# A change to a kernel

A Trainium2 kernel in raw Bass. Each change is traced through the code before it is run; then its result is given, and at the end why.

## The inputs

From the reference program:

~~~python
D_MODEL = 1024
BATCH = 1
SEQ = 2048
DEPTH = 1
N_META = 16
RWKV_HEADS = 16
RWKV_HEAD_DIM = 64
RWKV_WIDTH = RWKV_HEADS * RWKV_HEAD_DIM
LORA_W = 64
LORA_A = 64
SB_HEADS = 16
SB_HEAD_DIM = 64
SB_WIDTH = SB_HEADS * SB_HEAD_DIM
SB_BLOCK = 128
N_BRANCH = 2
RWKV_SHIFT_COLS = 3 * RWKV_WIDTH + LORA_W + LORA_A
IN_SIZES = (RWKV_SHIFT_COLS, RWKV_WIDTH, SB_WIDTH, SB_WIDTH, SB_WIDTH, SB_WIDTH, N_BRANCH * D_MODEL)
IN_COLS = RWKV_SHIFT_COLS + RWKV_WIDTH + 4 * SB_WIDTH + N_BRANCH * D_MODEL
RMS_EPS = 1e-6
GN_EPS = 64e-5
L2_EPS = 1e-12
DECAY_SCALE = 0.6065306597126334
kernel_name = "hybrid_rwkv7_stickbreaking_gated_layer"
_drawn_inputs = setup_inputs
def setup_inputs(seed: int = 0) -> dict:
    key = jax.random.key(seed)
    ks = jax.random.split(key, 18)
    f32 = jnp.float32
    def nrm(k, shape, s):
        return jax.random.normal(k, shape, f32) * s
    return {
        "x": nrm(ks[0], (BATCH, SEQ, D_MODEL), 1.0),
        "meta_tokens": nrm(ks[1], (N_META, D_MODEL), 1.0),
        "pre_norm_g": 1.0 + nrm(ks[2], (DEPTH, D_MODEL), 0.05),
        "post_norm_g": 1.0 + nrm(ks[3], (DEPTH, D_MODEL), 0.05),
        "w_in": nrm(ks[4], (DEPTH, D_MODEL, IN_COLS), D_MODEL ** -0.5),
        "rwkv_mu": jax.random.uniform(ks[5], (DEPTH, RWKV_SHIFT_COLS), f32),
        "rwkv_w0": nrm(ks[6], (DEPTH, RWKV_WIDTH), 0.5),
        "rwkv_w_up": nrm(ks[7], (DEPTH, LORA_W, RWKV_WIDTH), 0.5 * LORA_W ** -0.5),
        "rwkv_a0": nrm(ks[8], (DEPTH, RWKV_WIDTH), 0.5),
        "rwkv_a_up": nrm(ks[9], (DEPTH, LORA_A, RWKV_WIDTH), 0.5 * LORA_A ** -0.5),
        "rwkv_k_k": 0.85 + nrm(ks[10], (DEPTH, RWKV_WIDTH), 0.05),
        "rwkv_k_a": 1.0 + nrm(ks[11], (DEPTH, RWKV_WIDTH), 0.05),
        "rwkv_r_k": nrm(ks[12], (DEPTH, RWKV_HEADS, RWKV_HEAD_DIM), 0.1),
        "rwkv_gn_g": 1.0 + nrm(ks[13], (DEPTH, RWKV_WIDTH), 0.05),
        "rwkv_gn_b": nrm(ks[14], (DEPTH, RWKV_WIDTH), 0.02),
        "w_proj_rwkv": nrm(ks[15], (DEPTH, RWKV_WIDTH, D_MODEL), RWKV_WIDTH ** -0.5),
        "w_proj_sb": nrm(ks[16], (DEPTH, SB_WIDTH, D_MODEL), SB_WIDTH ** -0.5),
        "w_out": nrm(ks[17], (DEPTH, D_MODEL, D_MODEL), D_MODEL ** -0.5),
    }
def setup_inputs(seed=0):
    import zlib
    import numpy as np
    out = dict(_drawn_inputs(seed))
    spreads = {}
    factors = {'rwkv_k_k': 7.411, 'rwkv_gn_b': 4.931}
    for name, (base, spread) in spreads.items():
        noise = np.random.default_rng([zlib.crc32(name.encode()), seed]).standard_normal(out[name].shape)
        drawn = base * np.exp(spread * noise) if base else spread * noise
        out[name] = __import__('jax').numpy.asarray(drawn.astype(out[name].dtype))
    for name, factor in factors.items():
        out[name] = (out[name] * factor).astype(out[name].dtype)
    return out
~~~

## The kernel

This version passes the check below. Parts that the changes do not touch are left out, as marked.

~~~python
from collections import namedtuple
from contextlib import ExitStack
import concourse.bass as bass
from concourse import mybir
ALU = mybir.AluOpType
ACT = mybir.ActivationFunctionType
F32 = mybir.dt.float32
F32R = mybir.dt.float32r
P = 128
D = 1024
SEQ = 2048
META = 16
HEADS = 16
DH = 64
PAIRS = HEADS // 2
KC = D // P
CHUNK = 64
# ... lines 18 to 28 left out
        self.name, self.tok0, self.size = name, tok0, size
# ... lines 30 to 42 left out
def project_phase(nc, sem, t, io, scratch, half):
    SG, RG, N, T0 = half.streams, half.real, half.size, half.tok0
    G, C0 = len(SG), half.tok0 // CHUNK
    NCG = N // CHUNK
# ... lines 47 to 63 left out
    with ExitStack() as ctx:
        sb = lambda name, shape, dt=F32: ctx.enter_context(nc.sbuf_tensor(f"{name}{half.name}", shape, dt))
# ... lines 66 to 74 left out
        keep, grow = sb("keep", [P, NCG, CHUNK + 1]), sb("grow", [P, NCG, CHUNK])
# ... lines 76 to 145 left out
        def _(sp):
# ... lines 147 to 151 left out
            def rows(k):
# ... lines 153 to 173 left out
            def load_x(n):
                row, m, at = tiles[n]
# ... lines 176 to 179 left out
                else:
                    sp.dma_start(x[n % 4], io["x"][row:row + P, :]).then_inc(x_in[n % 4], 16)
            def constant(name, src, done):
                dst = stage[0][:, 0:P] if name == "ones_sum" else t[name][:, :]
                sp.dma_start(dst, io[src]).then_inc(done, 16)
# ... lines 185 to 205 left out
            with sp.Fori(0, PAIRS) as k:
                for j in range(BLOCKS):
# ... lines 208 to 214 left out
                    if j == BKS:
                        store_staged(k, BQ, "q_hi", 0)
                        for g, (at, size) in enumerate(RG):
# ... lines 218 to 220 left out
                            sp.dma_start(scratch["q_lo"][rows(k), c:c + size], q_lo[g][:, 0:size].bitcast(F32)).then_inc(ql_sent, 16)
                    if j == BVS:
                        for g, (at, size) in enumerate(SG):
# ... lines 224 to 226 left out
                            sp.dma_start(scratch["k_hi"][rows(k), c], k_hi[:, at:at + size].bitcast(F32)).then_inc(kh_sent, 16)
                            parted_by(sp, k, AT[BKS] + g)
                            sp.sem_inc(sp_go, 1)
                            sp.dma_start(scratch["k_lo"][rows(k), c], k_lo[:, at:at + size].bitcast(F32)).then_inc(kl_sent, 16)
                    if j == BGR:
                        for g, (at, size) in enumerate(SG):
# ... lines 233 to 242 left out
                            dst = scratch["kb"][c:c + n, :, bass.ds(k, 1), :].rearrange("n p o c -> p n (o c)")
                            sp.dma_start(dst[DH:P, :, :], kb[DH:P, cs, :, :].rearrange("p n a c -> p n (a c)")).then_inc(kb_sent, 16)
                            sp.dma_start(dst[0:DH, :, 0:CHUNK], kb[0:DH, cs, 1, :]).then_inc(kb_sent, 16)
                            sp.dma_start(dst[0:DH, :, CHUNK:], kb[0:DH, cs, 0, :]).then_inc(kb_sent, 16)
# ... lines 247 to 264 left out
                    if j == BM1:
# ... lines 266 to 268 left out
                        sp.dma_start(scratch["v_edge"][e0:e0 + PAIRS, rows(k)], edge[:, :]).then_inc(edge_sent, 16)
# ... lines 270 to 292 left out
        def _(pe):
# ... lines 294 to 301 left out
            def logits(k, g, at, size):
                if g:
                    now(pe, sig_done, k, g - 1)
                else:
                    pe.wait_ge(up_in, 16 * k + 16)
                    pe.wait_ge(edge_out, k + 1)
                    past(pe, bonus_done, k, G - 1)
                    past(pe, vt_out, k, G - 1)
                pe.matmul(low_bank[:, 0:size], up[0:DH, :], lora[0:DH, at:at + size], start=True, stop=True)
                pe.matmul(up_bank[:, 0:size], up[DH:P, :], lora[DH:P, at:at + size], start=True, stop=True).then_inc(logits_pe, 1)
# ... lines 312 to 360 left out
            def turn(n):
                row, m, at = tiles[n]
                pe.wait_ge(normed, n + 1)
                for part in range(2):
# ... lines 365 to 367 left out
                    for c in range(4):
                        first = P * (4 * part + c)
# ... lines 370 to 422 left out
        def _(act):
# ... lines 424 to 449 left out
            def sigmoids(k, g, at, size):
# ... lines 451 to 454 left out
                act.activation(rate[:, at:at + size], up_bank[:, 0:size], ACT.Sigmoid, bias=col(A0)).then_inc(sig_done, 1)
            def decays(k, g, at, size):
                now(act, run_done, k, g)
                act.activation(keep[:, chunks(at, size), 1:], by_chunk(run, at, size), ACT.Exp, scale=-DECAY_SCALE)
                act.activation(grow[:, chunks(at, size), :], by_chunk(run, at, size), ACT.Exp, scale=DECAY_SCALE).then_inc(exp_done, 1)
            def squares(k, g, at, size):
                mixes(act, k, BK, g)
                act.activation(unit[:, at:at + size], mix[1][:, at:at + size], ACT.Square, scale=col(K_K)).then_inc(sq_done, 1)
# ... lines 463 to 472 left out
            def to_stage(k, j, g, size, func):
# ... lines 474 to 477 left out
                dst = stage[s][:, 0:size]
                act.activation(dst.bitcast(F32R) if j == BQ else dst, bank[slot(i)][:, 0:size], func).then_inc(staged, 1)
# ... lines 480 to 499 left out
            def square_sums(n):
                row, m, at = tiles[n]
# ... lines 502 to 508 left out
            def tile_high_part(n):
                row, m, at = tiles[n]
# ... lines 511 to 573 left out
        def _(dve):
# ... lines 575 to 580 left out
            def shift(count, x, b, src, at, size, out, scalar):
# ... lines 582 to 586 left out
                dve.scalar_tensor_tensor(out[:, at + z:at + size], dif[:, z:size], scalar, src[:, z:size], ALU.mult, ALU.add).then_inc(mixed, 1)
# ... lines 588 to 590 left out
            def running(k, g, at, size):
                now(dve, sig_done, k, g)
                w = run[:, at:at + size]
                dve.tensor_tensor_scan(w, t["restart"][:, 0:size], w, 0.0, ALU.mult, ALU.add).then_inc(run_done, 1)
            def receptance(k, g, at, size):
# ... lines 596 to 598 left out
                dve.tensor_tensor(ar[:, chunks(at, size), 1, :], by_chunk(mix[0], at, size),
                                  keep[:, chunks(at, size), 1:], ALU.mult).then_inc(r_done, 1)
# ... lines 601 to 604 left out
            def bonus_terms(k, g, at, size):
                now(dve, kfin_done, k, g)
                sent_all(dve, bg_sent, k, len(RG))
                dve.scalar_tensor_tensor(bonus[:, at:at + size], mix[0][:, at:at + size], col(R_K),
                                         gain[:, at:at + size], ALU.mult, ALU.mult).then_inc(rk_done, 1)
            def unit_keys(k, g, at, size):
# ... lines 611 to 613 left out
                dve.scalar_tensor_tensor(unit[:, at:at + size], mix[1][:, at:at + size], col(K_K),
                                         unit[:, at:at + size], ALU.mult, ALU.mult).then_inc(kk_done, 1)
            def operands(k, g, at, size):
                cs = chunks(at, size)
                now(dve, kk_done, k, g)
                dve.tensor_tensor(ar[:, cs, 0, :], by_chunk(unit, at, size), keep[:, cs, 0:CHUNK], ALU.mult).then_inc(a_done, 1)
# ... lines 620 to 623 left out
                dve.scalar_tensor_tensor(kb[:, cs, 1, :], by_chunk(rate, at, size), -1.0, grow[:, cs, :],
                                         ALU.mult, ALU.mult).then_inc(b_done, 1)
            def bonuses(k, g, at, size):
                now(dve, bonus_pe, k, g)
                mixes(dve, k, BV, g)
                dve.tensor_tensor(bonus[:, at:at + size], low_bank[:, 0:size], mix[2][:, at:at + size],
                                  ALU.mult).then_inc(bonus_done, 1)
# ... lines 631 to 644 left out
            def gates(k, g, at, size):
# ... lines 646 to 648 left out
                gate = stage[store_of(i)][:, 0:size]
                dve.scalar_tensor_tensor(bonus[:, at:at + size], bonus[:, at:at + size], col(GN_B), gate,
                                         ALU.add, ALU.mult).then_inc(bg_done, 1)
                dve.tensor_scalar(gate, gate, col(GN_G), None, ALU.mult).then_inc(gg_done, 1)
            def normalise(n):
                row, m, at = tiles[n]
# ... lines 655 to 657 left out
                dve.tensor_scalar(hn[n % 3][0:m, :], x[n % 4][0:m, :], rinv[0:m, n:n + 1], None, ALU.mult).then_inc(normed, 1)
            def apply_gain(n):
                row, m, at = tiles[n]
# ... lines 661 to 664 left out
                for part in range(2):
                    ks = slice(4 * part, 4 * part + 4)
                    dve.wait_ge(turned, 2 * n + part + 1)
                    dve.tensor_tensor(gained[n % 3][:, ks, 0:m], turn_bank[(2 * n + part) % 3][:, :, 0:m],
                                      t["pre_g"][:, ks].unsqueeze(2).broadcast_to([P, 4, m]), ALU.mult).then_inc(gained_done, 1)
# ... lines 670 to 680 left out
            dve.memset(keep[:, :, 0:1], 1.0).then_inc(preset, 1)
# ... lines 682 to 696 left out
            if opening:
                dve.wait_ge(par_in, 16)
                by_pair = t["par"][:, 0:MU_LORA].rearrange("p (k c) -> p k c", c=N_COLS)
                dve.tensor_scalar(by_pair[:, :, OMKA], by_pair[:, :, K_A], -1.0, 1.0, ALU.mult, ALU.add).then_inc(adjusted, 1)
# ... lines 701 to 734 left out
        def _(pool):
            def final_keys(k, g, at, size):
# ... lines 737 to 740 left out
                pool.tensor_scalar(gain[:, at:at + size], rate[:, at:at + size], col(K_A),
                                   col(OMKA), ALU.mult, ALU.add).then_inc(gain_done, 1)
                now(pool, gain_done, k, g)
                mixes(pool, k, BK, g)
                pool.tensor_tensor(gain[:, at:at + size], gain[:, at:at + size], mix[1][:, at:at + size],
                                   ALU.mult).then_inc(kfin_done, 1)
# ... lines 747 to 749 left out
                pool.tensor_tensor(kb[:, chunks(at, size), 0, :], by_chunk(gain, at, size), grow[:, chunks(at, size), :],
                                   ALU.mult).then_inc(k_done, 1)
            def scaled_units(k, g, at, size):
                now(pool, kk_done, k, g)
                pool.tensor_tensor(rate[:, at:at + size], rate[:, at:at + size], unit[:, at:at + size],
                                   ALU.mult).then_inc(kka_done, 1)
# ... lines 756 to 766 left out
            with pool.Fori(0, PAIRS) as k:
                for g, (at, size) in enumerate(SG):
                    final_keys(k, g, at, size)
                for g, (at, size) in enumerate(SG):
                    scaled_units(k, g, at, size)
                for g, (at, size) in enumerate(SG):
                    value_steps(k, g, at, size)
QT = SEQ // P
GROUP = 4
GROUPS = QT // GROUP
def keys_of(qt):
    return META + P * (qt + 1)
def pieces_of(qt):
    out, end = [], keys_of(qt)
    while end:
        size = min(512, end)
        out.append((end - size, size))
        end -= size
    return out
GROUPS_ALL = HEADS * GROUPS
LEAD = 2
def rank(g):
    turn = g % (2 * GROUPS)
    return min(turn, 2 * GROUPS - 1 - turn)
def merged(slow, fast):
    out, a, b = [], 0, 0
    reach = max(1, len(slow) - LEAD)
    while a < len(slow) or b < len(fast):
        if b >= len(fast) or (a < len(slow) and (a + 1) * len(fast) <= b * reach):
            out.append(slow[a])
            a += 1
        else:
            out.append(fast[b])
            b += 1
    return out
def attention_schedule():
    logits, values = [], []
# ... lines 804 to 813 stand in the diff
            rows.append(("values", g, kt, nv))
            nv += 1
        values.append(rows)
    order = list(logits[0])
    for g in range(GROUPS_ALL):
        turn = g % (2 * GROUPS)
        following = logits[g + 1] if g + 1 < GROUPS_ALL else []
        if 0 < turn < 2 * GROUPS - 1 and rank(g) == 1 and rank(g + 1) == 0 and g + 2 < GROUPS_ALL:
            following = following + logits[g + 2]
        elif rank(g) == 0 and g + 2 < GROUPS_ALL and g:
            after = logits[g + 2 if turn else g + 1]
            middle = len(after) // 2
            following = after[:middle] if turn else after[middle:]
        order += merged(values[g], following)
    return order
def finishing(order, last_values, lag):
    out, steps, due = [], 0, []
    for e in order:
        out.append(e)
        if e[0] == "values":
            steps += 1
            while due and steps >= due[0][1]:
                out.append(("sum", due.pop(0)[0]))
            if e[3] == last_values[e[1]]:
                due.append((e[1], steps + lag + 1))
    return out + [("sum", g) for g, _ in due]
def attention_phase(nc, sem, t, io, scratch):
# ... lines 841 to 847 stand in the diff
        ps = lambda name, shape: ctx.enter_context(nc.psum_tensor(name, shape, F32))
        q_parts = [sb(f"q_parts{b}", [P, SEQ], F32R) for b in range(2)]
        k_high = [sb(f"k_high{b}", [P, META + SEQ], F32R) for b in range(2)]
        k_low = [sb(f"k_low{b}", [P, META + SEQ], F32R) for b in range(2)]
        dv = [sb(f"dv{b}", [P, 1 + QT, DH]) for b in range(2)]
        dv_diag = [sb(f"dv_diag{b}", [P, QT, DH]) for b in range(2)]
        longest = sum(keys_of(qt) for qt in range(QT - GROUP, QT))
        shortest = sum(keys_of(qt) for qt in range(GROUP))
        kept = [sb(f"kept{b}", [P, shortest if b >= 2 else longest]) for b in range(4)]
# ... lines 857 to 863 stand in the diff
        z = [ps(f"z{b}", [P, 512]) for b in range(ZB)]
        turned = [ps(f"turned{b}", [P, 512]) for b in range(TB)]
        acc = [ps(f"acc{b}", [P, 512]) for b in range(2)]
        const_in, cleared = sem("a_const_in"), sem("a_cleared")
        qk_first, v_first = [[sem(f"a_{x}_first{b}") for b in range(len(FIRST_PARTS))] for x in ("qk", "v")]
        qk_in, v_in = [sem(f"a_qk_in{b}") for b in range(2)], [sem(f"a_v_in{b}") for b in range(2)]
# ... lines 870 to 875 stand in the diff
        def reach(eng, s, count):
            if count > 0:
                eng.wait_ge(s, count)
        def head_of(g):
            return g // GROUPS
        def kept_in(g):
            turn = g % (2 * GROUPS)
            if rank(g) == 0:
                return 2 if turn == 0 else 3
            return (turn - 1) % 2
        def kept_earlier(g):
# ... lines 887 to 892 stand in the diff
            return max(0, kt - GROUP * rank(g))
        @block.sync
        def _(sp):
            def load(head, first, last, qk_sem, v_sem):
                u = head % 2
                rows = slice(DH * head, DH * head + DH)
                low, high = slice(0, DH), slice(DH, P)
                qs = slice(P * first, P * last)
                k0 = P * first + (META if first else 0)
                ks, src = slice(k0, P * last + META), slice(PAD + k0, PAD + P * last + META)
                sp.dma_start(q_parts[u][low, qs].bitcast(F32), scratch["q_hi"][rows, qs]).then_inc(qk_sem, 16)
                sp.dma_start(q_parts[u][high, qs].bitcast(F32), scratch["q_lo"][rows, qs]).then_inc(qk_sem, 16)
                for part in (low, high):
                    sp.dma_start(k_high[u][part, ks].bitcast(F32), scratch["k_hi"][rows, src]).then_inc(qk_sem, 16)
                    sp.dma_start(k_low[u][part, ks].bitcast(F32), scratch["k_lo"][rows, src]).then_inc(qk_sem, 16)
                tiles = slice(first, last)
                by_tile = scratch["dv"][CHUNK:TOK, rows].rearrange("(k p) c -> p k c", p=P)
                edge = scratch["v_edge"][:, rows].rearrange("(o k) c -> o k c", o=1)
                if first == 0:
                    sp.wait_ge(cleared, 2)
                    sp.dma_start(dv[u][0:META, 0, :], scratch["dv"][PAD:CHUNK, rows]).then_inc(v_sem, 16)
# ... lines 914 to 919 stand in the diff
            def store_y(g):
# ... lines 921 to 931 stand in the diff
                    load_gate(g + 2)
                if g % (2 * GROUPS) == 0:
                    head = head_of(g) + 1
                    load(head, 0, QT, qk_in[head % 2], v_in[head % 2])
                if g % (2 * GROUPS) == GROUPS - 1 and head_of(g) + 2 < HEADS:
                    head = head_of(g) + 2
                    load(head, 0, QT, qk_in[head % 2], v_in[head % 2])
            for b in range(2):
                sp.wait_ge(y_sent[b], 16 * (GROUPS_ALL // 2))
        @block.tensor
        def _(pe):
            def loads_of(head):
                return (head + 1) // 2 if head % 2 else head // 2
            def queries_and_keys(g):
                head = head_of(g)
                if head == 0:
                    pe.wait_ge(qk_first[min(rank(g), len(FIRST_PARTS) - 1)], 96)
                else:
                    pe.wait_ge(qk_in[head % 2], 96 * loads_of(head))
            def value_steps(g):
                head = head_of(g)
                if head == 0:
# ... lines 954 to 968 stand in the diff
                reach(pe, copied, num - TB + 1)
                at, size = key_tile(kt)
                for r in range(seen_by(g, kt), GROUP):
                    qt = GROUP * rank(g) + r
                    src = place(g, qt) + at
                    mm = pe.transpose(turned[num % TB][0:size, P * r:P * r + P], kept[kept_in(g)][:, src:src + size],
                                      t["identity"][:, :])
                mm.then_inc(turn_done, 1)
            def products(g, kt, num):
                u, half = head_of(g) % 2, DH * ((kt + 1) % 2)
                own = kt - GROUP * rank(g) >= 0
                last = kt >= GROUP * (rank(g) + 1) - 2
                c0 = P * seen_by(g, kt)
                c1 = c0 + P if own else c0
                out, part = acc[g % 2][half:half + DH, :], w[num % WB]
                if c1 < 512:
                    yield out[:, c1:512], dv[u][:, kt + 1, :], part[:, c1:512], kt <= 0, last and not own, not own
                if own:
                    yield out[:, c0:c1], dv_diag[u][:, kt, :], part[:, c0:c1], False, last, True
            def values(pair):
                g, kt, num = pair[-1]
                pe.wait_ge(copied, num + 1)
                if pair[0][1] < 0:
                    value_steps(g)
                    reach(pe, total_done, g - 1)
                left = [list(products(*one)) for one in pair]
                for step in range(2):
                    for mine in left:
                        if step < len(mine):
                            out, lhs, rhs, start, stop, final = mine[step]
                            mm = pe.matmul(out, lhs, rhs, start=start, stop=stop, skip_group_check=True)
                            if final:
                                mm.then_inc(value_done, 1)
            late = []
            def flush(lag):
                while late:
                    g, kt, _ = late[0]
                    size = 1 if kt == GROUP * (rank(g) + 1) - 1 else 2
                    if len(late) < size + lag:
                        break
                    values([late.pop(0) for _ in range(size)])
            for e in order:
                if e[0] == "logits":
                    logits(*e[1:])
                else:
                    turn(*e[1:])
                    late.append(e[1:])
                    flush(LAG)
            flush(0)
        @block.scalar
# ... lines 1019 to 1029 stand in the diff
                    c0 = P * seen_by(g, kt)
                    act.wait_ge(turn_done, num + 1)
                    if num == 0:
                        act.wait_ge(cleared, 2 + WB)
                    reach(act, value_done, num - WB + 1)
                    act.copy(w[num % WB][0:size, c0:512], turned[num % TB][0:size, c0:512]).then_inc(copied, 1)
                else:
                    g = e[1]
                    act.wait_ge(value_done, last_values[g] + 1)
                    reach(act, total_done, g)
# ... lines 1040 to 1074 stand in the diff
                pool.memset(tile[:, 0, :], 0.0).then_inc(cleared, 1)
            for tile in w:
                pool.memset(tile[:, :], 0.0).then_inc(cleared, 1)
LEVELS = [1, 4, 8, 16, 32]
LAST = len(LEVELS)
HP = PAIRS // 2
Programs = namedtuple("Programs", "sync tensor scalar vector gpsimd")
def rwkv_programs(nc, sem, t, io, scratch, tail):
    with ExitStack() as ctx:
        sb = lambda name, shape, dt=F32: ctx.enter_context(nc.sbuf_tensor(name, shape, dt))
        C = CHUNK
        grid = [P, PAIRS, C]
        tri, eye = sb("tri", [P, len(LEVELS), C]), sb("eye2", [P, C])
        full = [sb(f"full{h}", [P, P]) for h in range(2)]
        AR = [sb(f"AR{b}", [P, PAIRS, 2, C]) for b in range(3)]
        KB = [sb(f"KB{b}", [P, PAIRS, 2, C]) for b in range(3)]
        VU = [sb(f"VU{b}", [P, PAIRS, 2, DH]) for b in range(3)]
        KBt = [sb(f"KBt{b}", [P, PAIRS, 2, DH]) for b in range(3)]
# ... lines 1093 to 1096 left out
        TT = [sb(f"TT{b}", grid) for b in range(3)]
# ... lines 1098 to 1101 left out
        sq_high, sq_low = [sb(f"sq_{part}", grid, F32R) for part in ("high", "low")]
# ... lines 1103 to 1107 left out
        names = """const_in zeroed kbt_pe kbt_out st_pe nt_out st_out off_done tt_init t0_out x_pe x_out t_pe t_out tt_out
            r_pe r_out u_pe u_even u_odd s_pe s_sum s_done lv_pe lv_out ys_pe y_pe yc_out sq_out sq_high sq_low var_pe std_done rstd_done
            y_n1 y_n2 y_done"""
        s = {name: sem("r_" + name) for name in names.split()}
        ar_in, kb_in, v_in = [[sem(f"r_{x}_in{b}") for b in range(3)] for x in ("ar", "kb", "v")]
        gate_in, y_sent = [[sem(f"r_{x}{b}") for b in range(3)] for x in ("gate_in", "y_sent")]
        w_first_in, w_next_in = sem("r_w_first_in"), sem("r_w_next_in")
        y_first_in, y_next_in = sem("r_y_first_in"), sem("r_y_next_in")
        first_high, first_low, y_first_high, y_first_low = [sem("r_" + x) for x in (
            "first_high", "first_low", "y_first_high", "y_first_low")]
        def reach(eng, name, count):
            if count > 0:
                eng.wait_ge(s[name], count)
# ... lines 1121 to 1123 left out
        def inside(n, back, first=0):
# ... lines 1125 to 1133 left out
        def sync(sp):
# ... lines 1135 to 1154 left out
            def store(m, b):
                reach(sp, "y_done", m)
                sp.dma_start(scratch["y"][0:D, bass.ds(C * m - C, C)].rearrange("(k p) c -> p k c", p=P),
                             y_out[b][:, :, :]).then_inc(y_sent[b], 16)
# ... lines 1159 to 1185 left out
            for b in range(3):
                sp.sem_inc(y_sent[b], 16)
# ... lines 1188 to 1332 left out
        def scalar(act):
# ... lines 1334 to 1338 left out
            def body(n, b, turn):
# ... lines 1340 to 1349 left out
                for lv in range(1, LAST + 1):
                    if inside(n, 0):
                        for half in range(2):
                            reach(act, "t_pe", 10 * n + 2 * (lv - 1) + half + 1)
                            dst = T2[:, half, 0, :, :] if lv < LAST else TT[b][:, HP * half:HP * half + HP, :]
                            act.copy(dst, p_bank(half)[:, lv // LAST, :, :]).then_inc(s["t_out"], 1)
# ... lines 1356 to 1381 left out
        def vector(dve):
            def body(n, b, turn):
                b1, b2 = (b + 2) % 3, (b + 1) % 3
                def masked(h, src):
                    reach(dve, "nt_out", 2 * n + h + 1)
                    dve.tensor_tensor(scores[h][b][:, :, :], src[:, :, :],
                                      full[h][:, :].unsqueeze(1).broadcast_to([P, PAIRS, P]), ALU.mult).then_inc(s["st_out"], 1)
# ... lines 1389 to 1392 left out
                if inside(n, 1):
                    reach(dve, "r_pe", n)
                    reach(dve, "lv_out", n)
                    dve.tensor_tensor(R[:, :, :], chain[:, :, :], LV[:, :, :], ALU.add).then_inc(s["r_out"], 1)
# ... lines 1397 to 1405 left out
                for lv in range(1, LAST + 1):
                    if inside(n, 0):
                        for half in range(2):
                            reach(dve, "x_pe", 10 * n + 2 * (lv - 1) + half + 1)
                            dve.tensor_tensor(X[:, half, :, :], x_bank(half), eye[:, :].unsqueeze(1).broadcast_to([P, HP, C]),
                                              ALU.add).then_inc(s["x_out"], 1)
                    if lv == 1 and inside(n, 1) and n < NCH:
                        reach(dve, "s_pe", n)
                        reach(dve, "s_done", n - 1)
                        dve.tensor_tensor(S_sum[:, :, :], chain[:, :, :], S[b1][:, :, :], ALU.add).then_inc(s["s_sum"], 1)
# ... lines 1416 to 1432 left out
        def gpsimd(pool):
            def tt(out, a, b, op, name):
                pool.tensor_tensor(out, a, b, op).then_inc(s[name], 1)
            def body(n, b, turn):
# ... lines 1437 to 1439 left out
                if inside(n, 0):
                    reach(pool, "nt_out", 2 * n + 2)
                    for lv in range(1, LAST + 1):
# ... lines 1443 to 1446 left out
                        if lv == 1:
                            reach(pool, "t_pe", 10 * n)
                            reach(pool, "off_done", LAST * n + 1)
                            pool.tensor_tensor(T2[:, :, 1, :, :], off[0][:, :, :].rearrange("p (a k) c -> p a k c", a=2),
                                               eye[:, :].unsqueeze(1).unsqueeze(1).broadcast_to([P, 2, HP, C]),
                                               ALU.add).then_inc(s["tt_init"], 1)
# ... lines 1453 to 1457 left out
                if inside(n, 4, 1):
# ... lines 1459 to 1462 left out
                    pool.wait_ge(y_sent[c], 16 * (m // 3 + (1 if c else 0)))
# ... lines 1464 to 1475 left out
        def settled(eng):
# ... lines 1477 to 1480 left out
            for b in range(3):
                eng.wait_ge(y_sent[b], 16 + 16 * sum(1 for m in range(1, NCH) if m % 3 == b))
# ... lines 1483 to 1491 left out
GT = 512
Y_SLOTS, M_SLOTS, G_SLOTS = 3, 4, KC
GROUPS_T = SEQ // GT
AHEAD = 3
S_STAGES = GROUPS_T
STAGES = 2 * GROUPS_T
def weight_rows(io, wi):
    part, k = divmod(wi, KC)
    src, row = ((io["w_proj"], D), (io["w_proj"], 0), (io["w_out"], 0))[part]
    return src[row + P * k:row + P * k + P, :]
def y_tile(scratch, i):
    stage, k = divmod(i, KC)
    row = (D if stage < S_STAGES else 0) + P * k
    at = GT * (stage % S_STAGES)
# ... lines 1506 to 1520 left out
def tail_programs(nc, sem, t, io, out, scratch, tail, w_rest, mixed, chunks):
# ... lines 1522 to 1524 left out
    m_in = [sem(f"o_m_in{b}") for b in range(2)]
    m_high, m_low, product_o = sem("o_m_high"), sem("o_m_low"), sem("o_product")
    with ExitStack() as ctx:
        sb = lambda name, shape, dt=F32: ctx.enter_context(nc.sbuf_tensor(name, shape, dt))
# ... lines 1529 to 1532 left out
        gate = [sb(f"merge{b}", [P, GT]) for b in range(G_SLOTS)]
        other = [sb(f"other{b}", [P, GT]) for b in range(M_SLOTS)]
        bank = [ctx.enter_context(nc.psum_tensor(f"bb{b}", [P, GT], F32)) for b in range(KC)]
        w_in = [sem(f"b_w_in{b}") for b in range(2)]
        y_in = [sem(f"b_y_in{b}") for b in range(Y_SLOTS)]
        gate_in = [sem(f"b_gate_in{b}") for b in range(G_SLOTS)]
        other_in = [sem(f"b_other_in{b}") for b in range(M_SLOTS)]
        w_high, w_low, y_high, y_low = sem("b_w_high"), sem("b_w_low"), sem("b_y_high"), sem("b_y_low")
        chunk_used, product = sem("b_chunk_used"), sem("b_product")
        gated, added, sent = sem("b_gated"), sem("b_added"), [sem(f"b_sent{b}") for b in range(G_SLOTS)]
# ... lines 1543 to 1553 left out
        def parts(wi):
            part, k = divmod(wi, KC)
# ... lines 1556 to 1590 left out
        def branch_sync(sp):
# ... lines 1592 to 1597 left out
            def load_gate(stage, m):
                row = (D if stage < S_STAGES else 0) + P * m
# ... lines 1600 to 1602 left out
                sp.dma_start(gate[m][:, :], scratch["merge"][row:row + P, at:at + GT]).then_inc(gate_in[m], 16)
# ... lines 1604 to 1632 left out
        def branch_scalar(act):
            def store(stage, m):
# ... lines 1635 to 1639 left out
                act.dma_start(scratch["mixed"][P * m:P * m + P, at:at + GT], gate[m][:, :]).then_inc(sent[m], 16)
# ... lines 1641 to 1721 left out
    with ExitStack() as ctx:
        sb = lambda name, shape, dt=F32: ctx.enter_context(nc.sbuf_tensor(name, shape, dt))
# ... lines 1724 to 1731 left out
        acc = [ctx.enter_context(nc.psum_tensor(f"oo{b}", [P, D], F32)) for b in range(2)]
# ... lines 1733 to 1772 left out
        def output_tensor(pe):
            for n in range(TILES):
# ... lines 1775 to 1778 left out
                for half in range(2):
# ... lines 1780 to 1782 left out
                    for k in range(KC):
                        dst = acc[u][:, cols]
# ... lines 1785 to 1814 left out
def program(nc, io, out):
    with ExitStack() as ctx:
        taken = []
        def sem(name):
            taken.append(nc.alloc_semaphore(name))
            return taken[-1]
# ... lines 1821 to 1825 left out
        scratch = {
            "ar": dram("ar", (NCH, P, PAIRS, 2 * CHUNK)),
            "kb": dram("kb", (NCH, P, PAIRS, 2 * CHUNK)),
            "v_tok": dram("v_tok", (TOK, D)),
            "bg": dram("bg", (NCH - 1, P, PAIRS, CHUNK)),
            "gg": dram("gg", (NCH - 1, P, PAIRS, CHUNK)),
# ... lines 1832 to 1842 left out
        sb = lambda name, shape, dt=F32: ctx.enter_context(nc.sbuf_tensor(name, shape, dt))
        t = {"identity": sb("t_identity", [P, P]), "pre_g": sb("t_pre_g", [P, KC]), "eps": sb("t_eps", [P, 3]),
             "ones_sum": sb("t_ones_sum", [P, P], F32R), "w_end": sb("t_w_end", [P, NCH, PAIRS])}
        with ExitStack() as held:
            keep = lambda name, shape, dt=F32: held.enter_context(nc.sbuf_tensor(name, shape, dt))
# ... lines 1848 to 1859 left out
        with nc.Block() as block:
            @block.sync
            def _(sp):
# ... lines 1863 to 1866 left out
            def _(pe):
# ... lines 1868 to 1871 left out
            def _(act):
# ... lines 1873 to 1876 left out
            def _(dve):
# ... lines 1878 to 1881 left out
            def _(pool):
# ... lines 1883 to 1885 left out
def kernel(x, meta_tokens, pre_norm_g, post_norm_g, w_in, rwkv_mu, rwkv_w0, rwkv_w_up, rwkv_a0, rwkv_a_up,
# ... lines 1887 to 1909 left out
    before, upto = j < i, j <= i
# ... lines 1911 to 1930 left out
    for name, a in {**given, **constants}.items():
        arrays["in_" + name] = np.ascontiguousarray(a)
        io[name] = nc.dram_tensor("in_" + name, a.shape, mybir.dt.from_np(a.dtype), kind="ExternalInput").ap()
# ... lines 1934 to 1937 left out
~~~

## The check

Each version is built for the chip and then run in the instruction-level simulator with its race detector on. The run must end, and the outputs must be finite and agree with the reference within bounds. A version can fail by a data race, a semaphore race, a deadlock, NaN or inf, wrong values, a read of memory that it has not written, or a refusal by the build. The simulator fills memory that was never written with NaN and refuses most reads of bytes that still belong to an earlier tile.

## Change 1, to the kernel above

~~~diff
--- before.py
+++ after.py
@@ -804,10 +804,12 @@
     nl = nv = 0
     for g in range(GROUPS_ALL):
         rows = []
-        for qt in range(GROUP * rank(g), GROUP * (rank(g) + 1)):
-            for k0, size in pieces_of(qt):
-                rows.append(("logits", g, qt, k0, size, nl))
-                nl += 1
+        for qt in range(GROUP * rank(g), GROUP * (rank(g) + 1), 2):
+            mine, next_tile = pieces_of(qt), pieces_of(qt + 1)
+            for i in range(len(next_tile)):
+                pieces = [(x, *some[i]) for x, some in ((qt, mine), (qt + 1, next_tile)) if i < len(some)]
+                rows.append(("logits", g, [(*piece, nl + j) for j, piece in enumerate(pieces)]))
+                nl += len(pieces)
         logits.append(rows)
         rows = []
         for kt in range(-1, GROUP * (rank(g) + 1)):
@@ -841,7 +843,7 @@
     order = attention_schedule()
     LAG, ZB, TB, KB, WB = 3, 2, 4, 4, 8
     FIRST_PARTS = [(0, GROUP), (GROUP, 2 * GROUP), (2 * GROUP, QT)]
-    last_logits = {e[1]: e[5] for e in order if e[0] == "logits"}
+    last_logits = {e[1]: e[2][-1][3] for e in order if e[0] == "logits"}
     last_values = {e[1]: e[3] for e in order if e[0] == "values"}
     with ExitStack() as ctx:
         sb = lambda name, shape, dt=F32: ctx.enter_context(nc.sbuf_tensor(name, shape, dt))
@@ -857,7 +859,7 @@
         keep = [sb(f"keep{b}", [P, 512]) for b in range(KB)]
         w = [sb(f"w{b}", [P, 512]) for b in range(WB)]
         low_half = sb("low_half", [DH, 512])
-        total = sb("total", [DH, 512])
+        q_again = [sb(f"q_again{b}", [P, 512], F32R) for b in range(2)]
         gate = [sb(f"gate{b}", [DH, 512]) for b in range(2)]
         y = [sb(f"y_sb{b}", [DH, 512]) for b in range(2)]
         hidden = sb("hidden", [P, 512])
@@ -870,6 +872,7 @@
         logits_done, keep_done, scanned = sem("a_logits"), sem("a_keep"), sem("a_scanned")
         turn_done, copied, value_done = sem("a_turned"), sem("a_copied"), sem("a_values")
         half_done, total_done, y_done = sem("a_half"), sem("a_total"), sem("a_y")
+        again_in = [sem(f"a_again_in{b}") for b in range(2)]
         gate_in = [sem(f"a_gate_in{b}") for b in range(2)]
         y_sent = [sem(f"a_y_sent{b}") for b in range(2)]
         block = ctx.enter_context(nc.Block())
@@ -887,6 +890,12 @@
             return next((e for e in range(g - 1, -1, -1) if kept_in(e) == kept_in(g)), None)
         def place(g, qt):
             return sum(keys_of(x) for x in range(GROUP * rank(g), qt))
+        scan_earlier, latest = {}, {}
+        for e in order:
+            if e[0] == "logits":
+                for qt, _, _, num in e[2]:
+                    scan_earlier[num] = latest.get((e[1], qt))
+                    latest[e[1], qt] = num
         def key_tile(kt):
             return (0, META) if kt < 0 else (META + P * kt, P)
         def seen_by(g, kt):
@@ -914,6 +923,9 @@
                 sp.dma_start(dv[u][:, first + 1:last + 1, :], by_tile[:, tiles, :]).then_inc(v_sem, 16)
                 sp.dma_start(dv_diag[u][0:P - 1, tiles, :], by_tile[0:P - 1, tiles, :]).then_inc(v_sem, 16)
                 sp.dma_start(dv_diag[u][P - 1:P, tiles, :], edge[:, tiles, :]).then_inc(v_sem, 16)
+            def load_again(g):
+                row, at = DH * head_of(g), 512 * rank(g)
+                sp.dma_start(q_again[g % 2][DH:P, :].bitcast(F32), scratch["q_hi"][row:row + DH, at:at + 512]).then_inc(again_in[g % 2], 16)
             def load_gate(g):
                 row, at = D + DH * head_of(g), 512 * rank(g)
                 sp.dma_start(gate[g % 2][:, :], scratch["gates"][row:row + DH, at:at + 512]).then_inc(gate_in[g % 2], 16)
@@ -921,11 +933,18 @@
                 row, at = D + DH * head_of(g), 512 * rank(g)
                 sp.dma_start(scratch["y"][row:row + DH, at:at + 512], y[g % 2][:, :]).then_inc(y_sent[g % 2], 16)
             sp.dma_start(hidden[:, :], io["hidden"]).then_inc(const_in, 16)
+            load_again(0)
+            load_again(1)
             for p, (first, last) in enumerate(FIRST_PARTS):
                 load(0, first, last, qk_first[p], v_first[p])
             load_gate(0)
             load_gate(1)
+            sp.wait_ge(logits_done, last_logits[0] + 1)
+            load_again(2)
             for g in range(GROUPS_ALL):
+                if g + 3 < GROUPS_ALL:
+                    sp.wait_ge(logits_done, last_logits[g + 1] + 1)
+                    load_again(g + 3)
                 sp.wait_ge(y_done, g + 1)
                 store_y(g)
                 if g + 2 < GROUPS_ALL:
@@ -954,15 +973,20 @@
                     pe.wait_ge(v_first[min(rank(g), len(FIRST_PARTS) - 1)], 64 if rank(g) == 0 else 48)
                 else:
                     pe.wait_ge(v_in[head % 2], 64 * loads_of(head))
-            def logits(g, qt, k0, size, num):
+            def logits(g, pieces):
                 u = head_of(g) % 2
-                if k0 + size == keys_of(qt) and qt % GROUP == 0:
+                if any(k0 + size == keys_of(qt) and qt % GROUP == 0 for qt, k0, size, _ in pieces):
                     queries_and_keys(g)
-                reach(pe, keep_done, num - ZB + 1)
-                out = z[num % ZB][:, 0:size]
-                queries = q_parts[u][:, P * qt:P * qt + P]
-                pe.matmul(out, queries, k_high[u][:, k0:k0 + size], start=True, stop=False)
-                pe.matmul(out, queries, k_low[u][:, k0:k0 + size], start=False, stop=True).then_inc(logits_done, 1)
+                    pe.wait_ge(again_in[g % 2], 16 * (g // 2) + 16)
+                reach(pe, keep_done, pieces[-1][3] - ZB + 1)
+                for qt, k0, size, num in pieces:
+                    pe.matmul(z[num % ZB][:, 0:size], q_parts[u][:, P * qt:P * qt + P], k_high[u][:, k0:k0 + size],
+                              start=True, stop=False)
+                for x, (qt, k0, size, num) in enumerate(pieces):
+                    part = slice(0, DH) if x == 0 else slice(DH, P)
+                    at = P * (qt % GROUP)
+                    queries = q_parts[u][part, P * qt:P * qt + P] if x == 0 else q_again[g % 2][part, at:at + P]
+                    pe.matmul(z[num % ZB][:, 0:size], queries, k_low[u][part, k0:k0 + size], start=False, stop=True).then_inc(logits_done, 1)
             def turn(g, kt, num):
                 if kt < 0:
                     pe.wait_ge(scanned, last_logits[g] + 1)
@@ -1019,11 +1043,11 @@
         def _(act):
             for e in finishing(order, last_values, LAG):
                 if e[0] == "logits":
-                    _, g, qt, k0, size, num = e
-                    act.wait_ge(logits_done, num + 1)
-                    reach(act, scanned, num - KB + 1)
-                    act.activation(keep[num % KB][:, 0:size], z[num % ZB][:, 0:size], ACT.Sigmoid,
-                                   scale=-DH ** -0.5).then_inc(keep_done, 1)
+                    for qt, k0, size, num in e[2]:
+                        act.wait_ge(logits_done, num + 1)
+                        reach(act, scanned, num - KB + 1)
+                        act.activation(keep[num % KB][:, 0:size], z[num % ZB][:, 0:size], ACT.Sigmoid,
+                                       scale=-DH ** -0.5).then_inc(keep_done, 1)
                 elif e[0] == "values":
                     _, g, kt, num = e
                     _, size = key_tile(kt)
@@ -1040,35 +1064,36 @@
                     act.copy(low_half[:, :], acc[g % 2][DH:P, :]).then_inc(half_done, 1)
         @block.vector
         def _(dve):
+            def scan(g, qt, k0, size, num):
+                at = place(g, qt)
+                end = at + k0 + size
+                first = k0 + size == keys_of(qt)
+                dve.wait_ge(keep_done, num + 1)
+                if first and qt % GROUP == 0 and kept_earlier(g) is not None:
+                    dve.wait_ge(turn_done, last_values[kept_earlier(g)] + 1)
+                if not first:
+                    dve.wait_ge(scanned, scan_earlier[num] + 1)
+                data = keep[num % KB][:, 0:size][:, ::-1]
+                dst = kept[kept_in(g)][:, end - size:end][:, ::-1]
+                if first:
+                    dve.tensor_tensor_scan(dst, data, hidden[:, 512 - size:][:, ::-1], 1.0,
+                                           ALU.mult, ALU.max).then_inc(scanned, 1)
+                else:
+                    dve.tensor_tensor_scan(dst, data, data, kept[kept_in(g)][:, end:end + 1],
+                                           ALU.mult, ALU.bypass).then_inc(scanned, 1)
             dve.wait_ge(const_in, 16)
             for e in finishing(order, last_values, LAG):
                 if e[0] == "logits":
-                    _, g, qt, k0, size, num = e
-                    at = place(g, qt)
-                    end = at + k0 + size
-                    first = k0 + size == keys_of(qt)
-                    dve.wait_ge(keep_done, num + 1)
-                    if first and qt % GROUP == 0 and kept_earlier(g) is not None:
-                        dve.wait_ge(turn_done, last_values[kept_earlier(g)] + 1)
-                    if not first:
-                        dve.wait_ge(scanned, num)
-                    data = keep[num % KB][:, 0:size][:, ::-1]
-                    dst = kept[kept_in(g)][:, end - size:end][:, ::-1]
-                    if first:
-                        dve.tensor_tensor_scan(dst, data, hidden[:, 512 - size:][:, ::-1], 1.0,
-                                               ALU.mult, ALU.max).then_inc(scanned, 1)
-                    else:
-                        dve.tensor_tensor_scan(dst, data, data, kept[kept_in(g)][:, end:end + 1],
-                                               ALU.mult, ALU.bypass).then_inc(scanned, 1)
+                    for piece in e[2]:
+                        scan(e[1], *piece)
                 elif e[0] == "sum":
                     g = e[1]
                     dve.wait_ge(half_done, g + 1)
-                    reach(dve, y_done, g)
-                    dve.tensor_tensor(total[:, :], acc[g % 2][0:DH, :], low_half[:, :], ALU.add).then_inc(total_done, 1)
+                    reach(dve, y_sent[g % 2], 16 * (g // 2))
+                    dve.tensor_tensor(y[g % 2][:, :], acc[g % 2][0:DH, :], low_half[:, :], ALU.add).then_inc(total_done, 1)
                     dve.wait_ge(total_done, g + 1)
                     dve.wait_ge(gate_in[g % 2], 16 * (g // 2 + 1))
-                    reach(dve, y_sent[g % 2], 16 * (g // 2))
-                    dve.tensor_tensor(y[g % 2][:, :], total[:, :], gate[g % 2][:, :], ALU.mult).then_inc(y_done, 1)
+                    dve.tensor_tensor(y[g % 2][:, :], y[g % 2][:, :], gate[g % 2][:, :], ALU.mult).then_inc(y_done, 1)
         @block.gpsimd
         def _(pool):
             for tile in dv:
~~~

### Trace

1. The diff in order.
 - `attention_schedule`: each logits row now holds one or two pieces, from tiles `qt` and `qt + 1`, as `(qt, k0, size, num)`.
 - `last_logits`: reads `e[2][-1][3]`.
 - SBUF: `total` goes, `q_again` (two, [128,512] F32R) comes.
 - Semaphores: `again_in`, two.
 - `scan_earlier`: the previous piece of the same tile.
 - SP: `load_again`, plus waits on `logits_done`.
 - PE: `logits` handles a pair over `z[0]`/`z[1]`; the `k_low` product has K=64.
 - ACT: a loop over the pieces.
 - DVE: `scan`; the sum now goes straight into `y`, with a moved `y_sent` wait and the `y_done` wait removed.

2. Schedule. `pieces_of` gives 144 keys: one piece; 272: one; 400: one; 528: (16,512),(0,16). Group 0 rows are [qt0 n0, qt1 n1], [qt2 n2, qt3 n3], [qt3 n4]. Rank 3: qt 12 has 1680 keys (4 pieces), qt 13 1808 (4), qt 14 1936 (4), qt 15 2064 (5). `next_tile` is never the shorter list, so no piece is dropped. Numbers must rise in issue order. At g=6, `logits[7] + logits[8]`; at g=7 the first half of `logits[9]`; at g=8 the rest. Monotone. `finishing` reads `e[3]` only on values rows, and `logits(*e[1:])` gives `(g, pieces)`. These agree.

3. Arithmetic. `q_parts` is q_hi over q_lo; `k_high` and `k_low` repeat k_hi and k_lo in both halves. The first product is (q_hi+q_lo)·k_hi. The second was (q_hi+q_lo)·k_lo and is now q_hi·k_lo: x=0 uses partitions 0..63 of `q_parts`. For x=1, `q_again[g % 2][DH:P]` holds q_hi at columns 512*rank, indexed `P * (qt % GROUP)`; at qt=13, rank 3, that is 1536+128=1664=128*13. The same query. Only q_lo·k_lo is lost, a product of two rounding remainders, far below ordinary logit size.

4. Legality. Stationary and moving operands start at partition 64 together for x=1, 0 together for x=0; each 64 rows. That matches `up[DH:P, :]` with `lora[DH:P, ...]`. Output spans 128 partitions from 0. `q_again` is F32R, filled through `.bitcast(F32)` by an SP DMA, with equal dtypes on both sides, so no cast.

5. Do the two row tiles meet in one bank? `num` and `num+1` modulo ZB=2 always differ, and each `z` of 512 fp32 fills a bank. PSUM uses 2+4+2 = 8 banks. The Trainium skill's page on the PSUM buffer says row tiles may not write one bank at the same time; here the low tile writes one bank and the high tile the other. The full-array matmul before each shares rows with it. The start flags act on separate banks, so neither group clears the other's bits.

6. Bank reuse. `reach(pe, keep_done, pieces[-1][3] - ZB + 1)`: pair (2,3) waits for 2, so pieces 0 and 1 are read. Single 4 waits for 3, so piece 2 is read; bank 1 may still be under ACT but is untouched. Pair (5,6) waits for 5, freeing both. Each product bumps `logits_done` once in number order; the skill page on the tensor engine says matmuls complete in program order. ACT waits `num + 1` per piece. Closed.

7. `keep` and scans. ACT waits `scanned >= num-3` before reusing slot `num % 4`. For qt3's second piece, num 4, `scan_earlier` is 3 and DVE waits `scanned >= 4`; column `end:end+1` was the last output of piece 3. In rank 3, qt12's second piece is two numbers after its first and waits only for that one. The scan between writes another tile's columns. Slot reuse of `kept` is still gated on the first piece of the group's `qt % GROUP == 0`, the first scanned. PE turns wait for `last_logits[g] + 1`.

8. `q_again` writes and reads. Groups 0 and 1 load before any use. `load_again(2)` waits for `last_logits[0] + 1`; in the loop, `load_again(g+3)` waits for `last_logits[g+1] + 1`, the slot's previous user. PE waits `16 * (g // 2) + 16`: 16 for g=0,1, 32 for g=2,3, 512 for g=63 (32 loads per slot). The next load on a semaphore starts only after PE passed the preceding wait, so only one DMA is in flight on it. Only partitions 64..127 are written and only those are read.

9. Can SP's new waits deadlock? `load_again(G)` sits in iteration G-3, after `y_done >= G-3`, i.e. the sum of group G-4, and after logits of G-2. The earliest logits(G) stand in values(G-2), as for G=8 in values(6) and G=9 in values(7). Logits(G-2) come before those. The sum of G-4 is placed four value steps after its last value row; values(G-3) has at least 5 rows, so it comes first too. On PE a final pair is flushed once `late` holds 5, after three more turns, before ACT reaches that sum. Beginning: SP's wait for logits(0) follows `load(0, ...)` and both early `q_again` loads. End: g=61..63 skip the load. Iteration g waits for logits(g+1), complete inside values(g), which need `total_done >= g-1` and older stores only. No cycle.

10. Could PE's pair wait close a cycle? Pair (n, n+1) asks ACT for all pieces below n. ACT's copies before them need `value_done >= num-7`, while PE leaves at most 4 rows in `late`. DVE rows before them need earlier turns. No cycle.

11. The sum. DVE waits `y_sent[g % 2] >= 16 * (g // 2)`: 0 for g=0,1; 16 for g=2, store 0 landed. Only then does it write `y`. The in-place multiply waits for its own `total_done`. The removed `y_done` wait protected `total` between neighbouring groups; `y` alternates, and the previous tenant is g-2, multiplied and stored. That store is issued in SP iteration g-2, after logits(g-1), which precede sum(g). `low_half` is still guarded by `total_done`, and `gate` by `y_done`.

12. Space. Attention bytes per partition: q_parts 16384, k_high 16512, k_low 16512, dv 8704, dv_diag 8192, kept 59904+10752, keep 8192, w 16384, low_half 2048, q_again 4096, gate 4096, y 4096, hidden 2048: 177920. Growth is 2048 net. The printed `t` tensors add about 2 KiB, against 208 KiB usable. Whether `held` closes earlier and how many semaphores are alive are in lines left out.

13. Weighing. No fault is found. The riskiest new access is the rewrite of `q_again[g % 2]` while PE may read it, closed by `sp.wait_ge(logits_done, last_logits[g + 1] + 1)` and the `again_in` wait on PE; the new SP dependency runs backwards in the order. The residual risk is the semaphore count and the builder's view of the row tiles. The forecast is a pass.

Verdict before the run: it passes the check (chance of passing: 88 in 100).

### Result

The version passed the check. It also gave the right result on a Trainium2 chip.

## Why change 1 passed

A near version deadlocked:

~~~text
DeadlockException: Deadlock detected!
simulate(): machine quiescent with 5 timeline(s) still parked — deadlock:
  Core 0: PE waits for SP, SP waits for DVE, DVE waits for ACT, ACT waits for PE.
  The program has branches, so an instruction said to be still to come may never run.
  Core 0: PE is stuck at I-5773 (EventSemaphore, just before kernel.py:981): a_again_in0 (Sem121) is 64 and must be >= 80. SP I-4608 (DMACopy, kernel.py:928) would add 16, but comes 2 instructions after I-4605, where SP is stuck; 27 more instructions would add to it.
[cut]
~~~

From that version to this one:

~~~diff
--- before.py
+++ after.py
@@ -940,8 +940,10 @@
             load_gate(0)
             load_gate(1)
+            sp.wait_ge(logits_done, last_logits[0] + 1)
+            load_again(2)
             for g in range(GROUPS_ALL):
-                if g + 2 < GROUPS_ALL:
-                    sp.wait_ge(logits_done, last_logits[g] + 1)
-                    load_again(g + 2)
+                if g + 3 < GROUPS_ALL:
+                    sp.wait_ge(logits_done, last_logits[g + 1] + 1)
+                    load_again(g + 3)
                 sp.wait_ge(y_done, g + 1)
                 store_y(g)
~~~

The fragile point is when SP refills `q_again`. PE may not start a group's logits before `pe.wait_ge(again_in[g % 2], 16 * (g // 2) + 16)`, yet SP also waits for finished outputs.

The near version put `load_again(8)` in iteration 6, behind iteration 5's `y_done >= 6`, the result of group 5. The schedule merges nine value rows of group 6 with six logits rows of groups 7 and 8, so the first logits row of group 8 follows three value rows. `finishing` puts group 5's sum after the fourth. ACT and DVE take events in that order, so ACT meets group 8's logits first and waits for PE. The message shows this: `a_again_in0` is 64 (groups 0, 2, 4, 6) and must be 80 (group 8), with PE, SP, DVE, ACT in a ring. SP waits for DVE, and in the printed attention code `y_done` is the only semaphore raised by DVE that SP waits on; the last such wait ahead of `load_again(8)` is `y_done >= 6`, and the message puts that load only 2 instructions after the point where SP is stuck.

Here `load_again(g + 3)` runs in iteration 5 for group 8, behind only `y_done >= 5`. Group 4's sum follows the fourth value row of group 5, before those logits. `sp.wait_ge(logits_done, last_logits[g + 1] + 1)` still covers the slot's previous reader. The rule comes from the code: each engine's waits must point backwards in the shared order.

The trace in hindsight. The forecast was right. Step 9 decided it: it placed the load of group G behind the sum of G-4, and found that sum before the first logits of G, naming G=8 as the early case. Step 8 closed the overwrite of the slot.

Step 9 has one false detail: "a final pair is flushed once `late` holds 5". The value rows of a group number 5, 9, 13 or 17, so the last is single and is flushed at 1 + 3 = 4 rows, still after three more turns. The conclusion stands.

Step 12 left `held` and the live semaphores open because of left-out lines; the pass settles that the build accepted both, and the row tiles that step 13 left in doubt. The separate chip result supports the row-tile use on hardware.

To carry over. When a buffer reload is put on a queue that also waits for finished results, find the earliest place in the merged schedule that needs the reload and check that every result awaited ahead of it comes earlier on all engines, especially where the schedule pulls two groups forward.
